# A change to a kernel

A Trainium2 kernel in Tile. Each change is traced through the code before it is run; then its result is given, and at the end why.

## The inputs

From the reference program:

~~~python
D_MODEL = 1024
BATCH = 1
SEQ = 512
DEPTH = 2
GRID_W = 64
CTX_LEN = 256
N_MIXERS = 2
NORM_EPS = 1e-6
DN_QK_HEADS = 8
DN_V_HEADS = 16
DN_HEAD_K = 128
DN_HEAD_V = 128
DN_KEY_DIM = DN_QK_HEADS * DN_HEAD_K
DN_VAL_DIM = DN_V_HEADS * DN_HEAD_V
DN_CONV_DIM = 2 * DN_KEY_DIM + DN_VAL_DIM
DN_CONV_K = 5
DN_CHUNK = 64
DN_IN_DIM = DN_CONV_DIM + DN_VAL_DIM + 4 * DN_V_HEADS
DT_MIN = 0.001
DT_MAX = 0.1
ATT_Q_HEADS = 8
ATT_KV_HEADS = 2
ATT_HEAD_DIM = 128
ATT_Q_DIM = ATT_Q_HEADS * ATT_HEAD_DIM
ATT_KV_DIM = ATT_KV_HEADS * ATT_HEAD_DIM
ATT_IN_DIM = ATT_Q_DIM + 2 * ATT_KV_DIM + ATT_Q_DIM
ATT_BLOCK = 128
ROPE_THETA = 10000.0
N_DN_LAYERS = (DEPTH + N_MIXERS - 1) // N_MIXERS
N_ATT_LAYERS = DEPTH // N_MIXERS
kernel_name = 'hybrid_deltanet_gqa_dit'
F32 = jnp.float32
_drawn_inputs = setup_inputs
def setup_inputs(seed: int = 0) -> dict:
    key = jax.random.key(seed)
    ks = jax.random.split(key, 20)
    nrm = lambda k, shape, scale: jax.random.normal(k, shape, F32) * scale
    d = D_MODEL
    n_dn, n_att = N_DN_LAYERS, N_ATT_LAYERS
    a_log = jnp.log(jax.random.uniform(ks[8], (n_dn, 2, DN_V_HEADS), F32, 1.0, 16.0))
    dt = jnp.exp(jax.random.uniform(ks[9], (n_dn, 2, DN_V_HEADS), F32, math.log(DT_MIN), math.log(DT_MAX)))
    dt_bias = dt + jnp.log(-jnp.expm1(-dt))
    return {
        'x': nrm(ks[0], (BATCH, SEQ, d), 1.0),
        'c': nrm(ks[1], (BATCH, d), 1.0),
        'ctx': nrm(ks[2], (BATCH, CTX_LEN, d), 1.0),
        'c_ctx': nrm(ks[3], (d,), 1.0),
        'norm_g': 1.0 + nrm(ks[4], (DEPTH, d), 0.02),
        'ada_w': nrm(ks[5], (DEPTH, d, 3 * d), 0.5 * d ** -0.5),
        'ada_b': nrm(ks[6], (DEPTH, 3 * d), 0.02),
        'dn_w_in': nrm(ks[7], (n_dn, d, DN_IN_DIM), d ** -0.5),
        'dn_conv_w': nrm(ks[10], (n_dn, DN_CONV_K, DN_CONV_DIM), DN_CONV_K ** -0.5),
        'dn_a_log': a_log,
        'dn_dt_bias': dt_bias,
        'dn_o_norm_g': 1.0 + nrm(ks[11], (n_dn, DN_HEAD_V), 0.02),
        'dn_w_out': nrm(ks[12], (n_dn, DN_VAL_DIM, d), DN_VAL_DIM ** -0.5),
        'att_w_in': nrm(ks[13], (n_att, d, ATT_IN_DIM), d ** -0.5),
        'att_q_norm_g': 1.0 + nrm(ks[14], (n_att, ATT_HEAD_DIM), 0.02),
        'att_k_norm_g': 1.0 + nrm(ks[15], (n_att, ATT_HEAD_DIM), 0.02),
        'att_w_out': nrm(ks[16], (n_att, ATT_Q_DIM, d), ATT_Q_DIM ** -0.5),
        'final_norm_g': 1.0 + nrm(ks[17], (d,), 0.02),
    }
def setup_inputs(seed=0):
    import zlib
    import numpy as np
    out = dict(_drawn_inputs(seed))
    spreads = {}
    factors = {'ctx': 2.784,
     'c_ctx': 2.693,
     'norm_g': 8.0,
     'ada_b': 3.435,
     'dn_o_norm_g': 8.0,
     'att_q_norm_g': 8.0,
     'att_k_norm_g': 8.0,
     'final_norm_g': 2.874}
    for name, (base, spread) in spreads.items():
        noise = np.random.default_rng([zlib.crc32(name.encode()), seed]).standard_normal(out[name].shape)
        drawn = base * np.exp(spread * noise) if base else spread * noise
        out[name] = __import__('jax').numpy.asarray(drawn.astype(out[name].dtype))
    for name, factor in factors.items():
        out[name] = (out[name] * factor).astype(out[name].dtype)
    return out
~~~

## The kernel

This version passes the check below. Parts that the changes do not touch are left out, as marked.

~~~python
from contextlib import ExitStack
import numpy as np
import concourse.bass as bass
import concourse.tile as tile
from concourse import mybir
F32 = mybir.dt.float32
F32R = mybir.dt.float32r
I32 = mybir.dt.int32
AF = mybir.ActivationFunctionType
ALU = mybir.AluOpType
AX = mybir.AxisListType
PSUM = bass.MemoryType.PSUM
DRAM = bass.MemoryType.DRAM
P = 128
# ... lines 15 to 19 left out
QH, VH = 8, 16
# ... lines 21 to 26 left out
    same = (p[:, None] // 64) == (p[None, :] // 64)
# ... lines 28 to 69 left out
def backbone(tc, a, out):
    nc = tc.nc
    V, S, G, T = nc.vector, nc.scalar, nc.gpsimd, nc.tensor
# ... lines 73 to 190 left out
    on = ctile([P, 1], "ones")
    ones = on
    gcM = ap_.tile([P, 2, NT, VH], F32, tag="gcM", name="gcM", bufs=1)
    two = ap_.tile([P, 64], F32, tag="two", name="two", bufs=1)
# ... lines 195 to 198 left out
    square = st.tile([P, P], F32, tag="on", name="on")
# ... lines 200 to 214 left out
        S.activation(th0, cc, AF.Tanh, scale=0.5)
# ... lines 216 to 232 left out
    def x_copied(t, kh, E):
        (S.copy if E is S else V.tensor_copy)(xn[:, t, kh * 512:kh * 512 + 512], raw_x.pop((t, kh)).rearrange("p j c -> p (j c)"))
# ... lines 235 to 265 left out
    def ada_rows(q):
        ps, arows[q] = arows[q], st.tile([P, 512], F32, tag="rows", name=f"rows{q}", bufs=2)
        S.copy(arows[q], ps)
# ... lines 269 to 272 left out
    def ada_finished(i, ks, pc):
        pcv = pc.rearrange("p (v k j) -> p j v k", v=2, j=2)
        bb = chv[:, i * 24:i * 24 + 16].rearrange("p (v k) -> p v k", v=2)[:, :, ks]
        V.tensor_tensor(au[i][:, :, :, ks], pcv, bcast(bb, 1, 2), ALU.add)
        V.scalar_tensor_tensor(au[i][:, :, 1, ks], au[i][:, :, 1, ks], 1.0, bcast(chv[:, 48 + 8 * i:56 + 8 * i][:, ks], 1, 2), ALU.add, ALU.mult)
# ... lines 278 to 345 left out
    def late_rows(i, nb):
# ... lines 347 to 349 left out
        S.copy(room["rows"][:, nb // 2 % 2], ps)
# ... lines 351 to 391 left out
    def k_high(h):
# ... lines 393 to 396 left out
        S.copy(khl[h][0][:, :, :m], kw[h][:, :, :m])
# ... lines 398 to 400 left out
    def k_products(h, i, ks):
        wh, wl = khl[h]
        c0, n = SPAN[i]
        if ks[0] == 0:
# ... lines 405 to 407 left out
        for k in ks:
# ... lines 409 to 446 left out
    def k_copied(h):
        kt, pt = room["late"].tile([P, NT, P], F32, tag="tok", name=f"kt{h}", bufs=4), ktr.pop(h)
        ktok[h] = kt
        for i, t0, n in halves():
            S.copy(kt[:, t0:t0 + n], pt[i][:, :n])
# ... lines 452 to 463 left out
    def k_kept(h):
        kb = kb_[h] = room["late"].tile([P, NT, P], F32, tag="kb", name=f"kb{h}", bufs=2)
        for i, t0, n in halves():
            pb = kpb[h][i]
            if h % 2:
                S.copy(raw(kb, t0 * P + 64, [[P, n], [-64, 2], [1, 64]]), raw(pb, 0, [[P, n], [64, 2], [1, 64]]))
            else:
                S.copy(kb[:, t0:t0 + n], pb[:, :n])
# ... lines 472 to 477 left out
    def ab_copied(i):
# ... lines 479 to 482 left out
        S.copy(gt_["abc"][:, c0:c0 + n], kbank.pop(("ab", i))[:, :n])
# ... lines 484 to 487 left out
    def ab_kept():
        S.copy(gt("ab", [P, 4, NT, VH]).rearrange("p c t h -> p t c h"), gt_["p"].rearrange("p t (c h) -> p t c h", c=4))
# ... lines 490 to 527 left out
    def gate_copied():
        S.copy(gt("gc").rearrange("p d t h -> p (d t h)"), gt_["pg"][:, 0:192])
# ... lines 530 to 558 left out
    def lines_kept():
        pr = gt_["pr"]
        S.copy(gt("rowsT", [96, 2, P]), pr[:96, 2 * P:].rearrange("p (q t) -> p q t", q=2))
        rowsG = gt("rowsG", [96, 4, 2, 64])
        prg = pr[:96, 0:2 * P].rearrange("p (q t) -> p q t", q=4)
        S.copy(rowsG[:, :, 0], prg)
        for c in (0, 32):
            S.copy(rowsG[:, :, 1, c:c + 32], prg[:, :, 32 - c:64 - c])
# ... lines 567 to 608 left out
        S.activation(df, df, AF.Exp, scale=-1.0)
# ... lines 610 to 625 left out
    def m_masks_s(t):
        for gq, ps in enumerate(grams.pop(t)):
            S.copy(Gxs[t][:, gq * 4:gq * 4 + 4, 32:64], ps[:, :, 32:64])
# ... lines 629 to 679 left out
        S.activation(pn, pp, AF.Copy, scale=-1.0)
    def j_copies(t, b):
        c0, r = (b % 2) * 32, slice(b * 32, b * 32 + 32)
        for d in range(2):
            S.copy(room["Tt", t // 5][r, of(b, d), :, c0:c0 + 32], Us[t][r, d, lane(b, d)])
# ... lines 685 to 693 left out
    def j_end(t):
        pw = pws[t]
        for b in range(4):
            c0 = 32 - (b % 2) * 32
            S.copy(room["Tt", t // 5][b * 32:b * 32 + 32, of(b, b % 2), :, c0:c0 + 32], pw[b * 32:b * 32 + 32])
# ... lines 699 to 724 left out
    raw_w, split_w_, banks, accs_, sils, sums, turns = ({} for _ in range(7))
# ... lines 726 to 729 left out
    def w_high(n):
        c, h = heads[n]
        split_w_[n] = [ap_.tile([P, KT, P], F32R, tag=x, name=f"{x}_{c}{h}", bufs=3) for x in ("wh", "wl")]
        S.copy(split_w_[n][0], raw_w[n])
# ... lines 734 to 784 left out
        sums[n] = ap_.tile([P, NT, P], F32, tag="tok", name=f"sq_q{heads[n][1]}", bufs=2).rearrange("p t k -> p (t k)")
# ... lines 786 to 795 left out
    def sums_copied(n):
        S.copy(rq[:, :, heads[n][1]], turns.pop(n)[:, 0:NT])
    def head_copied(n):
# ... lines 799 to 801 left out
        for i, t0, m in halves():
            S.copy(vt[:, t0:t0 + m, :], pt[i][:, :m, :])
# ... lines 804 to 861 left out
        at = x.since
        if any(y.end is None for y in x.behind):
# ... lines 864 to 941 left out
        at = 0.5 + 0.1 * n
# ... lines 943 to 975 left out
        at = 18.0 + 6 * q
# ... lines 977 to 1084 left out
    pr_ = K("PE", 0.9, -60, gate_lines, after=[v_, bd], takes=["tr"], lands=0.1)
    lk = K("ACT", 1.35, g + 20, lines_kept, after=[pr_], holds=[("tr", pr_)], lands=0.1)
# ... lines 1087 to 1089 left out
    rows_of, through = None, []
# ... lines 1091 to 1094 left out
        first, through = nb >= 4 or nb < 2, []
# ... lines 1096 to 1221 left out
    at = T0 + N * SLOT - 60
# ... lines 1223 to 1250 left out
    def scale_steps(gi, runs=None):
        runs = runs or RUNS[gi]
# ... lines 1253 to 1270 left out
        return list(times(oss, None, or2)) + steps + list(times(fo, 128.0 ** -0.5, rq))
    fw_c = tc.tile_pool(name="fw", bufs=2, side="left", reuse_waits="tile")
    fw = fw_c.__enter__()
    psC_c = tc.tile_pool(name="psC", bufs=2, space=PSUM, reuse_waits="tile")
    pcx = psC_c.__enter__()
    for tag, n in (("ks", 2), ("pr", 1), ("pq", 1)):
        for j in range(n):
            pcx.tile([P, 2, 2, P] if n == 2 else [P, 2, 4, P], F32, tag=tag, name=f"{tag}_{j}", bufs=n)
    psU_c = tc.tile_pool(name="psU", bufs=1, space=PSUM, reuse_waits="tile")
    pux = psU_c.__enter__()
    if True:
        ch.tile([P, 4, P], F32, tag="r0", name="r_0", bufs=1)
        St = [ch.tile([P, 2, 2, P], F32, tag=f"S{hh}", name=f"S{hh}", bufs=1) for hh in range(QH)]
        for tag, shape, n in (("vn", [P, 4, P], 2), ("vd", [P, 4, P], 2), ("T", [P, VH, 64], 1), ("v", [P, VH, P], 1), ("QK", [P, VH, 64], 1),
                              ("kt", [P, QH, P], 1), ("kq0", [P, QH, P], 1), ("kq1", [P, QH, P], 2), ("o", [P, 4, P], 2), ("r1", [P, 4, P], 1)):
            for i in range(n):
                ch.tile(shape, F32, tag=tag, name=f"{tag}_first{i}", bufs=n)
        def where(s):
            n, sl, base = (4, s, 0) if s < 4 else (8, s - 4, 2)
            visit = 0 if sl < n // 2 else 1
            return base + (sl if visit == 0 else n - 1 - sl), visit
        loads = {}
        mark = [None]
        def load_step(s):
            nm = f"_{s}"
            t, visit = where(s)
            if s == 0:
                (Tt, QK, kt), v = opening["m"], opening["v"]
                loads[s] = (None, kt, v, Tt, QK)
                return
            if s % 2:
                Tt = ch.tile([P, VH, 64], F32, tag="T", name="cT" + nm, bufs=1)
                v = ch.tile([P, VH, P], F32, tag="v", name="cv" + nm, bufs=1)
                QK = ch.tile([P, VH, 64], F32, tag="QK", name="cQK" + nm, bufs=1)
                kt = ch.tile([P, QH, P], F32, tag="kt", name="ckt" + nm, bufs=1)
            k0 = ch.tile([P, QH, P], F32, tag="kq0", name="ck" + nm, bufs=1) if s % 2 else by_key_heads(even_tile(s, "k"))
            if not s % 2:
                Tt, QK = even_tile(s, "T"), even_tile(s, "QK")
                kt, v = by_key_heads(even_tile(s, "kt")), values_tile(s)
            kq = [k0, ch.tile([P, QH, P], F32, tag="kq1", name="cq" + nm)]
            for w, src in enumerate((k_d, q_d)):
                dma(kq[w], src[t])
            values_loaded(t, v)
            mark[0] = matrices_loaded(t, visit, Tt, QK, kt)
            loads[s] = (kq, kt, v, Tt, QK)
        live = {}
        prq = [pcx.tile([P, 2, 4, P], F32, tag=tag, name=f"{tag}_all", bufs=1) for tag in ("pr", "pq")]
        def products(x):
            s, p = divmod(x, 4)
            if p == 0:
                load_step(s)
            t, visit = where(s)
            kq, kt, v, Tt, QK = loads[s]
            if s == 0:
                live[x] = [v[:, 4 * p:4 * p + 4]]
                return
            r = ch.tile([P, 4, P], F32, tag=f"r{x % 2}", name=f"r{x}", bufs=1)
            o = O[t][:, 4 * p:4 * p + 4] if visit == 0 else ch.tile([P, 4, P], F32, tag="o", name=f"o{x}", bufs=2)
            for j in range(2):
                hh = 2 * p + j
                ks = pcx.tile([P, 2, 2, P], F32, tag="ks", name=f"ks{x}_{j}", bufs=2)
                for w in range(2):
                    for d in range(2):
                        r0 = (visit ^ d) * 64
                        T.matmul(ks[r0:r0 + 64, w], kq[w][:, hh, r0:r0 + 64], St[hh][:, d], start=True, stop=True)
                for i in range(2):
                    h = 2 * hh + i
                    V.scalar_tensor_tensor(r[:, 2 * j + i], ks[:, 0, i], negV[:, visit, t, h:h + 1], v[:, h], ALU.mult, ALU.add)
                for i in range(2):
                    h = 2 * hh + i
                    S.activation(o[:, 2 * j + i], ks[:, 1, i], AF.Copy, scale=egV[:, visit, t, h:h + 1])
                if s < 11:
                    g_ = glb[:, visit, :, t, 2 * hh:2 * hh + 2]
                    G.tensor_tensor(St[hh], St[hh], bcast(g_, 3, P), ALU.mult)
            if visit == 1:
                oh = O[t][:, 4 * p:4 * p + 4]
                G.tensor_tensor(oh, oh, o, ALU.add)
            live[x] = [r]
        def solve(x):
            s, p = divmod(x, 4)
# ... lines 1351 to 1357 stand in the diff
                        r0, o0 = hf * 64, (hf ^ j) * 64
                        T.matmul(pr_[o0:o0 + 64, j, i], Tt[r0:r0 + 64, 4 * p + 2 * j + i, :], r[r0:r0 + 64, 2 * j + i], start=True, stop=True)
            vn = ch.tile([P, 4, P], F32, tag="vn", name=f"vn{x}", bufs=2)
            (V.tensor_copy if x == 0 else S.copy)(vn.rearrange("p (j i) d -> p j i d", j=2), pr_)
            vd = None
            if s < 11:
                vd = ch.tile([P, 4, P], F32, tag="vd", name=f"vd{x}", bufs=2)
                for c in range(4):
                    h = 4 * p + c
                    el = (elX if c > 1 else elV)[:, visit, t, h:h + 1]
                    if s == 0 and p > 1:
                        if c % 2 == 0:
                            G.tensor_tensor(vd[:, c:c + 2], vn[:, c:c + 2], bcast((elX if c > 1 else elV)[:, visit, t, h:h + 2], 2, P), ALU.mult)
                    elif s == 0:
                        V.tensor_scalar(vd[:, c], vn[:, c], el, None, ALU.mult)
                    else:
                        S.activation(vd[:, c], vn[:, c], AF.Copy, scale=el)
            live[x] = [vn, vd]
        def update(x):
            s, p = divmod(x, 4)
            t, visit = where(s)
            kq, kt, v, Tt, QK = loads[s]
            vn, vd = live.pop(x)
            po = prq[x % 2][:, :, 2:4]
            for i in range(2):
                for j in range(2):
                    for hf in range(2):
                        r0, i0 = hf * 64, (hf ^ j) * 64
                        T.matmul(po[r0:r0 + 64, j, i], QK[i0:i0 + 64, 4 * p + 2 * j + i, :], vn[i0:i0 + 64, 2 * j + i], start=True, stop=True)
            if s < 11:
                su = pux.tile([P, 2, 2, 2, P], F32, tag="su", name=f"su{x}", bufs=1)
                for j in range(2):
                    hh = 2 * p + j
                    for c0 in (0, 64):
                        for d in range(2):
                            r0 = (visit ^ d ^ j) * 64
                            T.matmul(su[c0:c0 + 64, d ^ j, j], kt[r0:r0 + 64, hh, c0:c0 + 64], vd[r0:r0 + 64, 2 * j:2 * j + 2], start=True, stop=True)
            oh = O[t][:, 4 * p:4 * p + 4]
            ov = oh.rearrange("p (j i) d -> p j i d", j=2)
            if s == 0:
                S.copy(ov, po)
            else:
                V.tensor_tensor(ov, po, ov, ALU.add)
            if s < 11:
                for j in range(2):
# ... lines 1403 to 1409 stand in the diff
    SCALE = 128.0 ** -0.5
    GROUPS = (((0, 0, 192), (1, 64, 64), (5, 256, 64)), ((4, 128, 64), (3, 64, 192), (2, 0, 320)))
    ZCOLS = (((0, 256), (NCTX + 192, 128)), ((NCTX, 192), (NCTX + 320, 192)))
    units0 = [(gi, h) for gi in range(2) for h in range(VH)]
    raws, zs_, halves, scaled, turned, ready, wo_at = {}, {}, {}, {}, {}, {}, {}
    turning = {}
    def trt(nm):
        return turning["p"].tile([P, 2, 2, P], F32, tag="pt", name=nm).rearrange("p a b d -> p (a b) d")
    def out_load(n):
        gi, h = units0[n]
        w = fw.tile([P, D], F32, tag="w", name=f"wo{h}_{gi}")
        wo_at[n] = dma(w, a["dn_w_out"][0, h * P:(h + 1) * P, :]).ins
        raws[n] = w
    def gate_load(n):
        gi, h = units0[n]
        z = fw.tile([P, 3 * P], F32, tag="z", name=f"z{h}_{gi}")
        c = 0
        for c0, m in ZCOLS[gi]:
            dma(z[:, c:c + m], z_d[h, :, c0:c0 + m])
            c += m
        zs_[n] = z
    def out_high(n):
        gi, h = units0[n]
        wh = fw.tile([P, D], F32R, tag="wh", name=f"woh{h}_{gi}", bufs=3)
        S.copy(wh, raws[n])
        halves[n] = [wh]
    def out_low(n):
        gi, h = units0[n]
        wl = fw.tile([P, D], F32R, tag="wl", name=f"wol{h}_{gi}", bufs=3)
        G.tensor_tensor(wl, raws.pop(n), halves[n][0], ALU.subtract)
        halves[n].append(wl)
    ALL = (0, 1, 2)
    def out_scale(n, js=ALL):
        gi, h = units0[n]
        if js[0] == 0:
            scaled[n] = fw.tile([P, 3, P], F32, tag="so", name=f"so{h}_{gi}", bufs=2)
        for j in js:
            t = GROUPS[gi][j][0]
            S.activation(scaled[n][:, j], O[t][:, h], AF.Copy, scale=fo[:, SLOT[t], h:h + 1])
    def out_turn(n, js=ALL):
        if js[0] == 0:
            turned[n] = trt(f"pt{n}")
        for j in js:
            T.transpose(turned[n][:, j, :], scaled[n][:, j], ident)
    def out_gated(n, js=ALL):
        gi, h = units0[n]
        pt, z = turned[n], zs_[n]
        for j in js:
            t, off, st_ = GROUPS[gi][j]
            pj = pt[:, j].rearrange("p (a k) -> p a k", a=2)
            V.scalar_tensor_tensor(pj, pj, og, raw(z, off, [[st_, 2], [1, 64]]), ALU.mult, ALU.mult)
    def out_cast(n, js=ALL):
        gi, h = units0[n]
        if js[0] == 0:
            ready[n] = [fw.tile([P, 3, P], F32R, tag=f"y{i}", name=f"y{i}_{h}_{gi}") for i in range(2)]
        S.copy(ready[n][0][:, js[0]:js[-1] + 1], turned[n][:, js[0]:js[-1] + 1])
    def out_rest(n, js=ALL):
        a0, b0 = js[0], js[-1] + 1
        y = ready[n]
        V.tensor_tensor(y[1][:, a0:b0], turned[n][:, a0:b0], y[0][:, a0:b0], ALU.subtract)
    accs = {}
    def acc_of(gi, j):
        if (gi, j) not in accs:
            tag = ("ks", "pr", "pq")[j] if gi == 0 else ("pr", "ks", "pq")[j]
            if tag == "ks":
                accs[gi, j] = [pcx.tile([P, 2, 2, P], F32, tag="ks", name=f"po{gi}{j}{nh}", bufs=2).rearrange("p a b d -> p (a b d)") for nh in range(2)]
            else:
                t_ = pcx.tile([P, 2, 4, P], F32, tag=tag, name=f"po{gi}{j}", bufs=1).rearrange("p n a d -> p n (a d)")
                accs[gi, j] = [t_[:, nh] for nh in range(2)]
        return accs[gi, j]
    def out_product(n, j):
        gi, h = units0[n]
        y, ww = ready[n], halves[n]
        acc = acc_of(gi, j)
        for nh in range(2):
            for x, (i, k) in enumerate(PASS):
                T.matmul(acc[nh], y[i][:, j, :], ww[k][:, nh * 512:(nh + 1) * 512], start=h == 0 and x == 0, stop=h == VH - 1 and x == 2)
    ctx_chain, chain = scale_steps(0, ((0, 0, 2),)), scale_steps(0, ((2, 5, 1),))
    written0 = tc.manual_schedule(engines={T.engine, V.engine, S.engine, G.engine})
    written0.__enter__()
# ... lines 1490 to 1615 left out
        S.activation(pv, pv, AF.Identity, bias=b_, scale=s_)
# ... lines 1617 to 1625 left out
    for n in range(32):
# ... lines 1627 to 1668 left out
        if n in (18, 20, 23, 25):
            k0 = {18: 0, 20: 2, 23: 4, 25: 6}[n]
            wv = wkvs.pop(k0)
            S.copy(wkv[0][:, k0:k0 + 2], wv)
# ... lines 1673 to 1753 left out
    def kv_norm(tiles, nm, where=None):
# ... lines 1755 to 1760 left out
    def kv_values(tiles):
        for t in tiles:
            S.copy(vv[0][:, t], pkv[t][:, 256:512])
# ... lines 1764 to 1767 left out
    def transposed(x, dst, h0, c0, ps):
# ... lines 1769 to 1771 left out
        S.copy(hi, ps[:, :2])
# ... lines 1773 to 1830 left out
    at_c = tc.tile_pool(name="at", bufs=2, side="right", reuse_waits="tile")
    at = at_c.__enter__()
# ... lines 1833 to 1842 left out
    def q_products(p, t, ks):
        if t == 0 and ks[0] == 0:
            q_ready(p)
        wq = qTs["w", p]
        for k in ks:
# ... lines 1848 to 1884 left out
    def z_products(hq, ks):
        if ks[0] == 0:
            zts["w", hq] = zw if hq == 0 else load_z(hq)
        wz = zts["w", hq]
        for k in ks:
# ... lines 1890 to 1893 left out
        S.activation(zts[hq], z_bank(hq), AF.Tanh, scale=0.5)
# ... lines 1895 to 1924 left out
        S.activation(pr, pr, AF.Copy, scale=sm)
# ... lines 1926 to 1930 left out
    def turned(u, ps):
# ... lines 1932 to 1934 left out
        for i3 in range(2):
            S.copy(pTs[u // 2][0][:, i3 * 3:i3 * 3 + 3, (t % 2) * P:(t % 2 + 1) * P], ps[i3][:, :3])
# ... lines 1937 to 1947 left out
    def gated(u2):
# ... lines 1949 to 1953 left out
        S.copy(ys[0], y32)
# ... lines 1955 to 2093 left out
        cc_, (bank, b0) = slice(c0, c0 + n), place(t, c0)
# ... lines 2095 to 2098 left out
        c, (bank, b0) = slice(c0, c0 + n), place(t, c0)
# ... lines 2100 to 2149 left out
    jks.append(at.tile([P, NT, 256], F32, tag="pT0", name="jko2").rearrange("p t c -> p (t c)")[:, 0:D])
# ... lines 2151 to 2211 left out
~~~

## The check

Each version is built for the chip and then run in the instruction-level simulator with its race detector on. The run must end, and the outputs must be finite and agree with the reference within bounds. A version can fail by a data race, a semaphore race, a deadlock, NaN or inf, wrong values, a read of memory that it has not written, or a refusal by the build. The simulator fills memory that was never written with NaN and refuses most reads of bytes that still belong to an earlier tile. Tile gives a tile its slot at its first write; tiles of one tag take their slots in the order in which the code first writes them, while other ready work may be reordered; a deadlock over slots is found when the kernel is built. The race detector takes semaphore waits and drains, with what follows from them, as order. Queue order serves between TensorE's matmuls and transposes, except in the row-tile case below; on another engine it does not order a compute instruction's write after an earlier compute instruction's read, whatever the distance. It also counts as data races, when nothing orders them, two engines on one PSUM bank and 32-partition quadrant, reads included; two matmuls from different row tiles of one tiling mode into one bank and quadrant; and two Pool instructions in which different Q7 cores both read or both write the same 16 partitions, the cores being counted from each operand's start partition. A wait on an engine's compute instruction covers its earlier compute instructions. Most reads of SBUF or PSUM bytes last written under another tensor's name are refused, padding included.

## Change 1, to the kernel above

~~~diff
--- before.py
+++ after.py
@@ -1351,7 +1351,7 @@
             t, visit = where(s)
             Tt = loads[s][3]
             r, = live[x]
-            pr_ = prq[x % 2][:, :, 0:2]
+            pr_ = prq[x % 2][:, :, 0:2] if x < 47 else pcx.tile([P, 2, 2, P], F32, tag="ks", name="pr47", bufs=2)
             for i in range(2):
                 for j in range(2):
                     for hf in range(2):
@@ -1403,7 +1403,7 @@
                     hh = 2 * p + j
                     sj = raw(su[:, 0, 0] if j == 0 else su[:, 1, 1], 0, [[512 - 1024 * j, 2], [P, 2], [1, P]])
                     if s == 0:
-                        V.tensor_copy(St[hh], sj)
+                        (S.copy if j else V.tensor_copy)(St[hh], sj)
                     else:
                         V.tensor_tensor(St[hh], sj, St[hh], ALU.add)
     PASS = ((0, 0), (0, 1), (1, 0))
~~~

### Trace

1. The diff, hunk by hunk.
- Hunk 1, `solve`: for `x == 47` only, `pr_` becomes a new PSUM tile `pr47` of tag `"ks"` in `pcx`, shape `[P, 2, 2, P]` F32, `bufs=2`, in place of `prq[1][:, :, 0:2]`.
- Hunk 2, `update`: for `s == 0` and `j == 1`, the copy of `sj` (PSUM tile `su`, tag `"su"`, `bufs=1`) into SBUF `St[hh]` moves from VectorE to ScalarE. For `j == 0` it stays on VectorE.

2. Hunk 1, shape and banks. `x = 47` gives `s = 11`, `p = 3`, `where(11)` gives `t = 2 + (8 - 1 - 7) = 2`, `visit = 1`. The old view is `[P, 2, 2, P]`, the same shape as `pr47`, so `pr_[o0:o0 + 64, j, i]` and the `vn` copy index correctly. In the old tile `[P, 2, 4, P]` index `j` steps 4·128·4 = 2048 bytes, so each `j` had its own bank. `pr47` is 2·2·128·4 = 2048 bytes per partition: one bank for both `j`. The tag's size is unchanged, so no PSUM is added.

3. The matmuls into `pr47`, with `r0, o0 = hf * 64, (hf ^ j) * 64`, for `i = 0`:
- j=0, hf=0: rows 0–63, output partitions 0–63, byte 0.
- j=0, hf=1: rows 64–127, output partitions 64–127, byte 0.
- j=1, hf=0: rows 0–63, output partitions 64–127, byte 1024.
- j=1, hf=1: rows 64–127, output partitions 0–63, byte 1024.

`i = 1` repeats this at bytes 512 and 1536. The second and third matmuls are adjacent in the TensorE queue, come from row tiles 64 and 0, are both 64×64 tiles, and write quadrants 2 and 3 of the same bank. The first and fourth share quadrants 0 and 1 likewise. With the old view the pairs lay in different banks.

4. Does anything order them? The check says queue order does not serve across row tiles. The column ranges are disjoint, so there is no data dependency between the pairs. Tile gives two TensorE instructions on one bank queue order only. The Trainium skill's "PSUM — Partial Sum Buffer" states that two TensorE writes from different row tiles of one tiling mode into one bank and quadrant collide, and that software must synchronise them. All eight matmuls read `r47` and `Tt`; a wait on those producers, on VectorE or a DMA, does not cover an earlier one of the eight. No printed line closes this, so it is a race by the detector's rule in every order of the eight.

5. Values in `pr47`. Every matmul has `start=True, stop=True`, so clearing the bank's written-bits harms no accumulation. Two `i`, two `j` and two halves cover the whole tile before `S.copy` reads it.

6. Slots of `"ks"`. Users near the end: `ks47_0`, `ks47_1`, `pr47`, then `po00{nh}` from `acc_of(0, 0)`. `r47` is written by the VectorE reads of `ks47_0` and `ks47_1`; their ScalarE reads into `o` need nothing from `solve(47)`. Both slots therefore free without `pr47`. `pr47` frees after `S.copy(vn...)`. The two `po00` accumulators hold both slots for a long run; a deadlock would need their first write to precede `solve(47)`. The call order lies in lines 1490 to 1615, which are left out. `ks47_1` must already precede them, and `out_scale` reads `O[2]` only for group `gi = 1`, so the window is not closed by printed lines, nor shown open.

7. Hunk 2, banks of `su`. Shape `[P, 2, 2, 2, P]`: index 1 steps 512 elements (one bank), index 2 steps 256. For `j = 0`, `sj` starts at element 0 with step 512: elements 0–255 and 512–767, banks A and B. For `j = 1` it starts at 512 + 256 = 768 with step −512: elements 768–1023 and 256–511, banks B and A. These match the writes `su[c0:c0 + 64, d ^ j, j]` with `d` in order 0, 1, so all bytes read are written.

8. Do two engines now read one bank together? For `x = 0..3`, VectorE reads `su` for `St[0], St[2], St[4], St[6]` and ScalarE for `St[1], St[3], St[5], St[7]`, both on both banks and all four quadrants. Tile's bank tracker serialises any same-bank pair of two engines within one tensor, and both reads belong to `su{x}`, so a semaphore is generated. The `raw` helper's definition is left out; whether its view stays tracked under `su` cannot be read. The next `su` waits for the release, which depends on all accessors, ScalarE included.

9. Legality and neighbours of the new `S.copy`. ScalarE may read fp32 PSUM and write fp32 SBUF, and `k_kept` uses a negative step on its output. Its neighbour `S.copy(ov, po)` reads `prq`, a different tile. The next readers of `St[hh]`, the matmul and `G.tensor_tensor` in `products` at `s = 1`, get a read-after-write wait on ScalarE from Tile.

10. Weighing. The row-tile conflict in `pr47` follows from printed indices alone and holds on every schedule. The ScalarE/VectorE pair on `su` is expected to be serialised, and if not it is the same class of fault, met earlier. A slot deadlock at build is possible only through unseen ordering. The forecast is a data race on the single bank of `pr47` in `solve(47)`.

Verdict before the run: it fails with a data race (chance of passing: 7 in 100).

### Result

The version failed with a data race.

~~~text
PsumBankConflict: PSUM bank conflict (core 0): PE WRITE(pr47_9777) and the earlier PE WRITE(pr47_9777) both use PSUM bank 0, partitions 64-95, and nothing orders them: the earlier instruction is PE instruction #5341 and engine PE is only synchronized with PE instructions through #5323. PSUM collision: two Tensor Engine matmuls from different row tiles (stationary operands at SBUF partitions 64 and 0, tiling mode 64x64) write the same PSUM bank quadrant (partitions 64-127 and 64-127) without ordering. The PE array runs different row tiles of one tiling mode concurrently; on trn2 this is NRT error 1004 (PSUM_COLLISION) at 4 or more fp32 columns per matmul and silently wrong sums at 1-2 columns.
Prior Instruction I-9779 :  PE Matmult out=[dt.float32@pr47_9777_set+32768:[[512, 64], [1, 128]]] in=[dt.float32@r47_9732_set+32768:[[512, 64], [1, 128]], dt.float32@cT_11_9534_set+66304:[[1024, 64], [1, 64]]] start_tensor_calc=True stop_tensor_calc=True tile_size=(64, 64) tile_position=(64, 64) 
Current Instruction I-9780 :  PE Matmult wait:S[DVE_49]>=974 out=[dt.float32@pr47_9777_set+33024:[[512, 64], [1, 128]]] in=[dt.float32@r47_9732_set+256:[[512, 64], [1, 128]], dt.float32@cT_11_9534_set+896:[[1024, 64], [1, 64]]] start_tensor_calc=True stop_tensor_calc=True tile_size=(64, 64) tile_position=(0, 64) 
~~~

## Trying a fix

Step 3 found this fault. I-9779 is its second matmul (j=0, hf=1, row tile 64, offset 32768); I-9780 is its third (j=1, hf=0, row tile 0, offset 33024). Both write partitions 64-127 of bank 0. Each j needs its own bank: a second "ks" tile supplies it.

~~~diff
--- before.py
+++ after.py
@@ -1352,12 +1352,19 @@
             Tt = loads[s][3]
             r, = live[x]
-            pr_ = prq[x % 2][:, :, 0:2] if x < 47 else pcx.tile([P, 2, 2, P], F32, tag="ks", name="pr47", bufs=2)
+            if x < 47:
+                pr_ = [prq[x % 2][:, j, 0:2] for j in range(2)]
+            else:
+                pr_ = [pcx.tile([P, 2, 2, P], F32, tag="ks", name=f"pr47_{j}", bufs=2)[:, 0] for j in range(2)]
             for i in range(2):
                 for j in range(2):
                     for hf in range(2):
                         r0, o0 = hf * 64, (hf ^ j) * 64
-                        T.matmul(pr_[o0:o0 + 64, j, i], Tt[r0:r0 + 64, 4 * p + 2 * j + i, :], r[r0:r0 + 64, 2 * j + i], start=True, stop=True)
+                        T.matmul(pr_[j][o0:o0 + 64, i], Tt[r0:r0 + 64, 4 * p + 2 * j + i, :], r[r0:r0 + 64, 2 * j + i], start=True, stop=True)
             vn = ch.tile([P, 4, P], F32, tag="vn", name=f"vn{x}", bufs=2)
-            (V.tensor_copy if x == 0 else S.copy)(vn.rearrange("p (j i) d -> p j i d", j=2), pr_)
+            if x < 47:
+                (V.tensor_copy if x == 0 else S.copy)(vn.rearrange("p (j i) d -> p j i d", j=2), prq[x % 2][:, :, 0:2])
+            else:
+                for j in range(2):
+                    S.copy(vn[:, 2 * j:2 * j + 2], pr_[j])
             vd = None
             if s < 11:
~~~

Within each bank the two row tiles now write opposite partition halves, as in the old view. Both "ks" slots pass from ks47 to pr47 and then likely to po00, with no PSUM added. The second slot must also await its ks47 readers, all written in the code before solve(47). The new risk is a slot deadlock through left-out call order; the failing version built with one such tile, so it looks small. The su copies had already run. Chance of passing: 86 in 100.

The patched version passed the check.

The run shows that the build finds no deadlock over the `"ks"` slots and that the race detector reports no race; the patched version was not run on a chip. The patch cures the fault and keeps both hunks. The sentence "Each j needs its own bank" is stricter than the rule: a wait between the conflicting matmuls would also order them. It gives up the single tile: `pr47_1` also waits for the readers of `ks47_1`, and `vn47` takes two ScalarE copies. That `po00` follows in these slots is a guess at left-out lines.

## Why change 1 failed

The rule that decides the case stands in the message and in the Trainium skill's "PSUM — Partial Sum Buffer", as step 4 has it: different row tiles of one tiling mode must not write one bank and quadrant unsynchronised.

The kernel before the change ran the same matmuls in the same order. What protected them was the view of `prq`, in which each bank and partition half is written by one row tile only. A chip would be harmed: these matmuls write 128 fp32 columns, and error 1004 is raised from 4.

The trace in hindsight. Steps 3 and 4 decided it, and both hold.

Step 6 rested on the left-out call order; the build found no deadlock over the `"ks"` slots, with one tile there and then with two, which settles it for both versions. Step 8 rested on the left-out `raw` helper and on Tile tracking its view of `su`. The patched version keeps `(S.copy if j else V.tensor_copy)(St[hh], sj)` and drew no race in the simulator, so the possible second fault did not appear there.

To carry over. When a PSUM output of 64×64-tiled matmuls moves to a tile of another shape, recompute which index steps a 2 KiB bank, and check that no bank and quadrant is written from two different row tiles without a wait.
